# A change to a kernel

A Trainium2 kernel in Tile. Each change is traced through the code before it is run; then its result is given, and at the end why.

## The inputs

From the reference program:

~~~python
D_MODEL = 1024
BATCH = 1
SEQ = 512
DEPTH = 2
MEM_LEN = 256
HEAD_DIM = 64
N_SB_HEADS = 8
N_FOX_HEADS = 8
N_MEM_HEADS = 4
MEM_HEAD_DIM = 128
SB_W = N_SB_HEADS * HEAD_DIM
FOX_W = N_FOX_HEADS * HEAD_DIM
MEM_W = N_MEM_HEADS * MEM_HEAD_DIM
N_BRANCH = 3
IN_W = 3 * SB_W + 3 * FOX_W + N_FOX_HEADS + MEM_W
D_FF = ((8 * D_MODEL // 3 + 127) // 128) * 128
Q_BLOCK = 128
RMS_EPS = 1e-6
kernel_name = 'hybrid_sb_fox_mem_macaron'
_drawn_inputs = setup_inputs
def setup_inputs(seed: int = 0) -> dict:
    key = jax.random.key(seed)
    ks = jax.random.split(key, 32)
    L = DEPTH
    def w(k, shape, fan_in):
        return jax.random.normal(k, shape, jnp.float32) * (fan_in ** -0.5)
    def gain(k, shape):
        return 1.0 + 0.05 * jax.random.normal(k, shape, jnp.float32)
    return {
        'x': jax.random.normal(ks[0], (BATCH, SEQ, D_MODEL), jnp.float32),
        'mem': jax.random.normal(ks[1], (BATCH, MEM_LEN, D_MODEL), jnp.float32),
        'ffn1_pre_g': gain(ks[2], (L, D_MODEL)),
        'ffn1_post_g': gain(ks[3], (L, D_MODEL)),
        'ffn1_w_gate': w(ks[4], (L, D_MODEL, D_FF), D_MODEL),
        'ffn1_w_up': w(ks[5], (L, D_MODEL, D_FF), D_MODEL),
        'ffn1_w_down': w(ks[6], (L, D_FF, D_MODEL), D_FF),
        'mix_pre_g': gain(ks[7], (L, D_MODEL)),
        'mix_post_g': gain(ks[8], (L, D_MODEL)),
        'w_in': w(ks[9], (L, D_MODEL, IN_W), D_MODEL),
        'b_forget': 2.0 + 0.5 * jax.random.normal(ks[10], (L, N_FOX_HEADS), jnp.float32),
        'mem_norm_g': gain(ks[11], (D_MODEL,)),
        'w_mem_kv': w(ks[12], (L, D_MODEL, 2 * MEM_W), D_MODEL),
        'w_gate': w(ks[13], (L, D_MODEL, N_BRANCH * D_MODEL), D_MODEL),
        'b_gate': 0.02 * jax.random.normal(ks[14], (L, N_BRANCH * D_MODEL), jnp.float32),
        'w_br_sb': w(ks[15], (L, SB_W, D_MODEL), SB_W),
        'w_br_fox': w(ks[16], (L, FOX_W, D_MODEL), FOX_W),
        'w_br_mem': w(ks[17], (L, MEM_W, D_MODEL), MEM_W),
        'w_out': w(ks[18], (L, D_MODEL, D_MODEL), D_MODEL),
        'ffn2_pre_g': gain(ks[19], (L, D_MODEL)),
        'ffn2_post_g': gain(ks[20], (L, D_MODEL)),
        'ffn2_w_gate': w(ks[21], (L, D_MODEL, D_FF), D_MODEL),
        'ffn2_w_up': w(ks[22], (L, D_MODEL, D_FF), D_MODEL),
        'ffn2_w_down': w(ks[23], (L, D_FF, D_MODEL), D_FF),
    }
def setup_inputs(seed=0):
    import zlib
    import numpy as np
    out = dict(_drawn_inputs(seed))
    spreads = {}
    factors = {'mem_norm_g': 5.854, 'b_gate': 7.169}
    for name, (base, spread) in spreads.items():
        noise = np.random.default_rng([zlib.crc32(name.encode()), seed]).standard_normal(out[name].shape)
        drawn = base * np.exp(spread * noise) if base else spread * noise
        out[name] = __import__('jax').numpy.asarray(drawn.astype(out[name].dtype))
    for name, factor in factors.items():
        out[name] = (out[name] * factor).astype(out[name].dtype)
    return out
~~~

## The kernel

This version passes the check below. Parts that the changes do not touch are left out, as marked.

~~~python
import math
from contextlib import ExitStack
import concourse.bass as bass
import concourse.tile as tile
from concourse import mybir
from concourse.masks import make_identity
from concourse._compat import with_exitstack
F32 = mybir.dt.float32
F32R = mybir.dt.float32r
BF16 = mybir.dt.bfloat16
AF = mybir.ActivationFunctionType
ALU = mybir.AluOpType
AX = mybir.AxisListType
PSUM = bass.MemoryType.PSUM
P = 128
EPS = 1e-6
@with_exitstack
def kernel_body(
    ctx: ExitStack,
    tc: tile.TileContext,
    x: bass.AP,
    mem: bass.AP,
# ... lines 23 to 45 left out
):
    nc = tc.nc
    _, S, D = x.shape
    M = mem.shape[1]
    L = w_in.shape[0]
    NT = S // P
    ND = D // P
    MT = M // P
    HD = 64
    NP = 4
    NH = 8
    HEAD_ROWS = ((slice(0, HD), slice(HD, P), 0), (slice(HD, P), slice(0, HD), 1))
    NMH = 4
    FF_CHUNKS = (6, 8, 8)
    TRI = (0, 512, 896, 1152)
    TRIW = 1408
    QLO = (0, 128, 256, 256)
    cst = ctx.enter_context(tc.tile_pool(name="cst", bufs=1))
    sb = ctx.enter_context(tc.tile_pool(name="sb", bufs=1))
    ps = ctx.enter_context(tc.tile_pool(name="ps", bufs=1, space=PSUM))
    nc.scalar.preload_act_table_set("natural_log_exp_and_others")
    ident = cst.tile([P, P], F32, name="ident")
    make_identity(nc, ident)
    ident16 = cst.tile([P, P], BF16, name="ident16")
    mean_w = cst.tile([P, P], F32, name="mean_w")
    nc.vector.memset(mean_w[:], 1.0 / D)
    eps_t = cst.tile([P, 1], F32, name="eps_t")
    nc.vector.memset(eps_t[:], EPS)
    one_t = cst.tile([P, 1], F32, name="one_t")
    nc.vector.memset(one_t[:], 1.0)
    negones = cst.tile([P, P], F32R, name="negones")
    negtri = cst.tile([P, P], F32R, name="negtri")
    causal16 = cst.tile([P, P], BF16, name="causal16")
    strict16 = cst.tile([P, P], BF16, name="strict16")
    sel = cst.tile([104, NH], F32R, name="sel")
    def tmp(name):
        return sb.tile([P, S], F32, tag="f32t", bufs=5, name=name)
    BUFS = {"u": 4, "v": 6, "q": 2, "k": 2, "o": 8, "tri": 2, "raw": 2, "rs": 1, "wh": 4, "wl": 4, "f": 4}
    def stile(shape, tag, name, dt=F32R):
        return sb.tile(shape, dt, tag=tag, bufs=BUFS[tag], name=name)
    def blk(tag, name):
        return stile([P, 2, S], tag, name)
    def pbank(tag, name):
        return ps.tile([P, S], F32, tag=tag, bufs=4, name=name)
    gain_srcs = (ffn1_pre_g, ffn1_post_g, mix_pre_g, mix_post_g, ffn2_pre_g, ffn2_post_g)
    LD = L * ND
    gains = cst.tile([P, 6, L, ND], F32, name="gains")
    memg = cst.tile([P, ND], F32, name="memg")
    nbgate = cst.tile([P, L, 3 * ND], F32, name="nbgate")
    bfor = cst.tile([104, L], F32, name="bfor")
    vec0 = cst.tile([LD, P], F32, name="vec0")
    nc.sync.dma_start(vec0[:], gain_srcs[0].rearrange("l (d p) -> (l d) p", p=P))
    def first_gain():
        pt = pbank("z", "vec0_t")
        nc.tensor.transpose(pt[:, 0:LD], vec0[:], ident[0:LD, 0:LD])
        nc.scalar.copy(gains[:, 0].rearrange("p l d -> p (l d)"), pt[:, 0:LD])
# ... lines 102 to 117 left out
    def more_constants():
        nc.vector.tensor_copy(ident16[:], ident[:])
        t0 = tmp("c0")
        nc.vector.memset(t0[:, :P], -1.0)
        nc.vector.tensor_copy(negones[:], t0[:, :P])
        nc.gpsimd.affine_select(out=t0[:, P:2 * P], in_=t0[:, :P], pattern=[[-1, P]], compare_op=ALU.is_ge,
                                fill=0.0, base=0, channel_multiplier=1)
        nc.vector.tensor_copy(negtri[:], t0[:, P:2 * P])
        nc.vector.memset(t0[:, 2 * P:3 * P], 0.0)
        nc.gpsimd.affine_select(out=t0[:, 3 * P:], in_=t0[:, 2 * P:3 * P], pattern=[[-1, P]], compare_op=ALU.is_ge,
                                fill=-1e30, base=0, channel_multiplier=1)
        nc.vector.tensor_copy(causal16[:], t0[:, 3 * P:])
        nc.gpsimd.affine_select(out=t0[:, 3 * P:], in_=t0[:, 2 * P:3 * P], pattern=[[1, P]], compare_op=ALU.is_gt,
                                fill=-1e30, base=0, channel_multiplier=-1)
        nc.vector.tensor_copy(strict16[:], t0[:, 3 * P:])
        t1 = tmp("c1")
        nc.vector.memset(t1[:104, :8], 0.0)
        for c in (0, 32, 64, 96):
            nc.vector.tensor_scalar(t1[c:c + 8, :8], ident[c:c + 8, c:c + 8], -1.0, None, ALU.mult)
        nc.vector.tensor_copy(sel[:], t1[:104, :8])
        nc.vector.memset(bfor[:], 0.0)
        with nc.allow_non_contiguous_dma(reason="small vectors"):
            for c in (0, 32, 64, 96):
                nc.gpsimd.dma_start(bfor[c:c + 8, :], b_forget.rearrange("l h -> h l"))
    HALVES = (slice(0, S // 2), slice(S // 2, S))
    FULL = slice(0, S)
    def halves_of(c):
        return [h for h in HALVES if c.start <= h.start < c.stop]
    def split(h_ap, l_ap, src, scale=None):
        if scale is None:
            nc.scalar.copy(h_ap, src)
            nc.vector.tensor_tensor(l_ap, src, h_ap.bitcast(F32), ALU.subtract)
        else:
            nc.scalar.activation(h_ap, src, AF.Copy, scale=scale)
            nc.vector.scalar_tensor_tensor(l_ap, src, scale, h_ap.bitcast(F32), ALU.mult, ALU.subtract)
    def log1p_exp(t, z, bias=0.0):
        nc.scalar.activation(t, z, AF.Exp, bias=bias)
        nc.vector.tensor_scalar(t, t, 2.0 ** 62, None, ALU.min)
        nc.scalar.activation(t, t, AF.Ln, bias=one_t[:t.shape[0]])
    def sigmoid_neg(t, z, bias):
        log1p_exp(t, z, bias=bias)
        nc.vector.scalar_tensor_tensor(t, z, bias, t, ALU.add, ALU.max)
        nc.scalar.activation(t, t, AF.Exp, scale=-1.0)
    def mm3(pt, lh, ll, rh, rl, start, stop, free=False):
        nc.tensor.matmul(pt, lh, rh, start=start, stop=False, skip_group_check=free)
        nc.tensor.matmul(pt, lh, rl, start=False, stop=False, skip_group_check=free)
        nc.tensor.matmul(pt, ll, rh, start=False, stop=stop, skip_group_check=free)
    def gemm(pt, units, m, act, ks=None):
        last = sum(un.nk for un in units) - 1
        for un in units:
            for k in range(un.nk):
                kk = un.k0 + k
                if ks is not None and kk not in ks:
                    continue
                c = slice(m * P, (m + 1) * P)
                ah, al = act(kk)
                mm3(pt, un.h[:, k, c], un.l[:, k, c], ah, al, kk == 0, kk == last)
                yield 3 * pt.shape[1] * PE_US
    def pair_act(ts):
        return lambda k, c=FULL: (ts[k // 2][:, k % 2, 0, c], ts[k // 2][:, k % 2, 1, c])
    def list_act(ts):
        return lambda k, c=FULL: (ts[k][:, 0, c], ts[k][:, 1, c])
    PE_US = 1 / 2370.0
    class Unit:
        def __init__(self, src, k0, nk, c0, ncol, name, scale=None):
            self.src, self.k0, self.nk, self.c0, self.ncol, self.name, self.scale = src, k0, nk, c0, ncol, name, scale
            self.h = None
        def load(self):
            if self.h is not None:
                return
            shape = [P, self.nk, self.ncol]
            raw = stile(shape, "raw", "raw_" + self.name, F32)
            nc.sync.dma_start(raw[:], self.src[self.k0 * P:(self.k0 + self.nk) * P, self.c0:self.c0 + self.ncol]
                              .rearrange("(k p) c -> p k c", p=P))
            self.h = stile(shape, "wh", "wh_" + self.name)
            self.l = stile(shape, "wl", "wl_" + self.name)
            split(self.h[:], self.l[:], raw[:], scale=self.scale)
    def wpair(src, ktiles, c0, name, scale=None):
        return [Unit(src, k, min(4, ktiles - k), c0, 256, f"{name}_{k}", scale) for k in range(0, ktiles, 4)]
    class Queue:
        AHEAD = 4
        def __init__(self):
            self.jobs, self.at, self.gen, self.hold = [], 0, None, False
        def add(self, units, run):
            self.jobs.append((units, run))
            return len(self.jobs)
        def step(self, limit):
            while True:
                if self.gen is None:
                    if self.at >= limit:
                        return None
                    for un in self.jobs[self.at][0]:
                        un.load()
                    if not self.hold:
                        self.load_ahead()
                    self.gen = self.jobs[self.at][1]()
                for us_ in self.gen:
                    return us_
                self.gen = None
                self.at += 1
        def load_ahead(self):
            ahead, i = 0, self.at + 1
            while i < len(self.jobs) and ahead < self.AHEAD:
                for un in self.jobs[i][0]:
                    un.load()
                    ahead += 1
                i += 1
            self.hold = False
        def until(self, n):
            while self.step(n) is not None:
                pass
        def weave(self, chain, limit):
            t = 0.0
            for kind, us_ in chain:
                if kind == "pe":
                    t += us_
                    continue
                if kind == "load":
                    self.load_ahead()
                    continue
                ready = t + us_
                while t < ready:
                    dt = self.step(limit)
                    t = ready if dt is None else t + dt
    Q = Queue()
    def newton_rstd(r, nt, ms):
        nc.scalar.activation(r, ms, AF.Ln, bias=eps_t[:])
        nc.scalar.activation(r, r, AF.Exp, scale=-0.5)
        nc.vector.scalar_tensor_tensor(nt, ms, EPS, r, ALU.add, ALU.mult)
        nc.vector.scalar_tensor_tensor(nt, nt, -0.5, r, ALU.mult, ALU.mult)
        nc.vector.scalar_tensor_tensor(r, nt, 1.5, r, ALU.add, ALU.mult)
    class Norm:
        def __init__(self, name, tag=None):
            self.name, self.last = name, {}
            self.acc = stile([P, S], tag, "acc_" + name, F32) if tag else tmp("acc_" + name)
        def square(self, d, src, c):
            if d == 0:
                nc.scalar.square(self.acc[:, c], src)
                return
            sq = tmp(f"sq_{self.name}_{d}_{c.start}")
            nc.scalar.square(sq[:, c], src)
            self.accumulate(d, sq[:, c], c)
        def square2(self, i, src, c):
            n = c.stop - c.start
            sq = tmp(f"sq_{self.name}_{i}_{c.start}")
            s2 = sq[:, :2 * n].rearrange("p (e q) -> p e q", e=2)
            nc.scalar.square(s2, src)
            if i == 0:
                nc.gpsimd.tensor_tensor(self.acc[:, c], s2[:, 0], s2[:, 1], ALU.add)
            else:
                for e in range(2):
                    self.accumulate(2 * i + e, s2[:, e], c)
        def accumulate(self, d, sq, c):
            if d == ND - 1:
                self.last[c.start] = sq
            else:
                nc.gpsimd.tensor_tensor(self.acc[:, c], self.acc[:, c], sq, ALU.add)
        def rstd(self, c):
            pt = pbank("z", f"ms_{self.name}_{c.start}")
            nc.tensor.matmul(pt[:, c], mean_w[:], self.acc[:, c], start=True, stop=False)
            nc.tensor.matmul(pt[:, c], mean_w[:], self.last[c.start], start=False, stop=True)
            r = self.acc[:, c]
            newton_rstd(r, tmp(f"nt_{self.name}_{c.start}")[:, c], pt[:, c])
            return r.unsqueeze(1).broadcast_to([P, 2, c.stop - c.start])
    hT = []
    hsave = nc.dram_tensor("hsave", (ND // 2, P, 2, S), F32, kind="Internal").ap()
    def new_h(name):
        hT[:] = [stile([P, 2, S], "o", f"h{name}_{i}", F32) for i in range(ND // 2)]
    def new_f(name):
        return [stile([P, 2, S], "f", f"{name}_{i}", F32) for i in range(ND // 2)]
    class Sub:
        def __init__(self, name, g_post, g_pre, deferred=False):
            self.name, self.g_post, self.g_pre, self.deferred = name, g_post, g_pre, deferred
            self.us, self.turned = [], {}
        def begin(self):
            self.fs, self.nrm = new_f("f" + self.name), Norm("f" + self.name)
        def gained(self, d, c):
            f = self.fs[d // 2][:, d % 2]
            for h in halves_of(c):
                self.nrm.square(d, f[:, h], h)
            nc.scalar.activation(f[:, c], f[:, c], AF.Copy, scale=self.g_post[:, d:d + 1])
        def alloc(self):
            if not self.us:
                self.nxt = Norm("h" + self.name, "rs" if self.deferred else None)
                self.us = [stile([P, 2, 2, S], "u", f"us_{self.name}_{i}") for i in range(ND // 2)]
        def pre_h(self, i, c):
            for e in range(2):
                nc.scalar.activation(self.us[i][:, e, 0, c], hT[i][:, e, c], AF.Copy,
                                     scale=self.g_pre[:, 2 * i + e:2 * i + e + 1])
        def pre_l(self, i, c):
            for e in range(2):
                nc.vector.scalar_tensor_tensor(self.us[i][:, e, 1, c], hT[i][:, e, c],
                                               self.g_pre[:, 2 * i + e:2 * i + e + 1],
                                               self.us[i][:, e, 0, c].bitcast(F32), ALU.mult, ALU.subtract)
        def residual(self, c):
            r = self.nrm.rstd(c)
            for i in range(ND // 2):
                f, h = self.fs[i][:, :, c], hT[i][:, :, c]
                nc.vector.tensor_tensor(f, f, r, ALU.mult)
                nc.vector.tensor_tensor(h, h, f, ALU.add)
                if self.deferred:
                    self.pre_h(i, c)
                    if i > 0:
                        self.pre_l(i - 1, c)
                else:
                    self.nxt.square2(i, h, c)
                    for e in range(2):
                        nc.scalar.activation(f[:, e], h[:, e], AF.Copy, scale=self.g_pre[:, 2 * i + e:2 * i + e + 1])
            if self.deferred:
                self.pre_l(ND // 2 - 1, c)
                for i in range(ND // 2):
                    self.nxt.square2(i, hT[i][:, :, c], c)
        def normed(self, c):
            r = self.nxt.rstd(c)
            for i in range(ND // 2):
                f = self.fs[i][:, :, c]
                nc.vector.tensor_tensor(f, f, r, ALU.mult)
                split(self.us[i][:, :, 0, c], self.us[i][:, :, 1, c], f)
        def token_h(self):
            self.hs = [stile([P, D], "v", f"hs{t}", F32) for t in range(NT)]
            for t in range(NT):
                for hf in range(2):
                    self.turn(hT, t, hf)
                    (nc.scalar.copy if hf else nc.vector.tensor_copy)(self.hs[t][:, hf * S:(hf + 1) * S], self.turned.pop((t, hf))[:])
                    yield 0.45
        def turn(self, src, t, hf):
            pt = self.turned[t, hf] = pbank("z", f"tt{t}_{hf}")
            for e in range(4):
                nc.tensor.transpose(pt[:, e * P:(e + 1) * P], src[2 * hf + e // 2][:, e % 2, t * P:(t + 1) * P], ident[:])
        def finish(self, c):
            tiles = range(c.start // P, c.stop // P)
            yield ("wait", W_RSTD)
            if c == HALVES[0]:
                for t in tiles:
                    self.turn(self.fs, t, 0)
            n = len(tiles)
            pt = pbank("z", f"ms_out{c.start}")
            for i, t in enumerate(tiles):
                for k, sq in enumerate((self.nrm.acc[:, c], self.nrm.last[c.start])):
                    nc.tensor.matmul(pt[:, i:i + 1], sq[:, i * P:(i + 1) * P], mean_w[:, 0:1],
                                     start=(i == 0 and k == 0), stop=(i == n - 1 and k == 1))
            st = sb.tile([P, 2 * n], F32, tag="st4", bufs=4, name=f"rst{c.start}")
            r, nt = st[:, :n], st[:, n:]
            newton_rstd(r, nt, pt[:, :n])
            for hf in range(2):
                for t in tiles:
                    if (t, hf) not in self.turned:
                        self.turn(self.fs, t, hf)
            yield ("pe", 1.5)
            for hf in range(2):
                for i, t in enumerate(tiles):
                    o = self.hs[t][:, hf * S:(hf + 1) * S]
                    nc.vector.scalar_tensor_tensor(o, self.turned.pop((t, hf))[:], r[:, i:i + 1], o, ALU.mult, ALU.add)
                    nc.sync.dma_start(out[0, t * P:(t + 1) * P, hf * S:(hf + 1) * S], o)
            if c == HALVES[0]:
                yield ("wait", 5.0)
                for t in range(c.stop // P, NT):
                    self.turn(self.fs, t, 0)
                yield ("pe", 0.9)
        def factors(self):
            yield ("wait", W_DF0)
            self.nxt.rstd(HALVES[0])
            yield ("pe", 0.9)
            yield ("wait", W_DF1)
            self.nxt.rstd(HALVES[1])
            yield ("pe", 0.9)
        def chain(self, c):
            self.alloc()
            Q.hold = True
            yield ("wait", W_RSTD)
            self.residual(c)
            yield ("load", 0)
            yield ("pe", 0.9)
            if self.deferred:
                if c == HALVES[0]:
                    yield ("wait", W_DF)
                else:
                    yield from self.factors()
                return
            yield ("wait", W_RES)
            self.normed(c)
            yield ("pe", 0.9)
            yield ("wait", W_U)
    W_DF, W_DF0, W_DF1 = 9.0, 4.0, 12.0
    W_RSTD, W_RES, W_U = 2.0, 8.0, 2.5
    def ffn(l, src, wg, wu, wd, dst, name, aside=None):
        hid, st = {}, {}
        tags = ["q"] * 2 + ["k"] * 2 + ["o"] * 4 + ["v"] * 2
        act = lambda k, c=FULL: pair_act(src.us)(k, c)
        def hidden(f, pg, pu):
            s, r = tmp(f"s{name}_{f}"), src.nxt.acc
            nc.vector.tensor_tensor(s[:], pg[:], r[:], ALU.mult)
            nc.scalar.activation(s[:], s[:], AF.Silu)
            nc.vector.tensor_tensor(s[:], pu[:], s[:], ALU.mult)
            nc.gpsimd.tensor_tensor(s[:], s[:], r[:], ALU.mult)
            hid[f] = blk(tags[f % len(tags)], f"hid{name}_{f}")
            split(hid[f][:, 0], hid[f][:, 1], s[:])
            if f == sum(FF_CHUNKS) - 1:
                tc.keep_in_program_order(nc.scalar.preload_act_table_set("natural_log_exp_and_others"))
        def halved(f, ug, uu, half):
            if half == 0:
                st["p"] = [pbank("mm", f"p{x}{name}_{f + m}") for x in "gu" for m in range(2)]
            c = HALVES[half]
            for i, pt in enumerate(st["p"]):
                yield from gemm(pt[:, c], (ug, uu)[i // 2], i % 2, lambda k: act(k, c))
            if half == 1:
                for m in range(2):
                    hidden(f + m, st["p"][m], st["p"][2 + m])
        def gates(f, ug):
            st[f] = [pbank("mm", f"pg{name}_{f + m}") for m in range(2)]
            for m in range(2):
                yield from gemm(st[f][m][:], ug, m, act)
        def ups(f, uu):
            for m in range(2):
                pu = pbank("mm", f"pu{name}_{f + m}")
                yield from gemm(pu[:], uu, m, act)
                hidden(f + m, st[f][m], pu)
        def down_out(ci, d, pt, c):
            if ci == 0 and d == 0:
                dst.begin()
            f = dst.fs[d // 2][:, d % 2, c]
            if ci == 0:
                nc.scalar.copy(f, pt[:, c])
            else:
                nc.vector.tensor_tensor(f, f, pt[:, c], ALU.add)
            if ci == len(FF_CHUNKS) - 1:
                dst.gained(d, c)
        f0, marks = 0, {}
        for ci, nch in enumerate(FF_CHUNKS):
            for f in range(f0, f0 + nch, 2):
                ug = wpair(wg[l], ND, f * P, f"g{name}_{f}")
                uu = wpair(wu[l], ND, f * P, f"u{name}_{f}")
                if f == 0:
                    marks["first_a"] = Q.add(ug + uu, lambda ug=ug, uu=uu: halved(0, ug, uu, 0))
                    marks["first_b"] = Q.add([], lambda ug=ug, uu=uu: halved(0, ug, uu, 1))
                else:
                    Q.add(ug, lambda f=f, ug=ug: gates(f, ug))
                    Q.add(uu, lambda f=f, uu=uu: ups(f, uu))
            if ci == 0 and name == "a0":
                Q.add([], vectors)
            if aside is not None and ci == len(FF_CHUNKS) - 1:
                Q.add([], aside)
            hact = lambda k, c=FULL, f0=f0: (hid[f0 + k][:, 0, c], hid[f0 + k][:, 1, c])
            down(wd[l, f0 * P:(f0 + nch) * P], nch, hact, lambda d, pt, c, ci=ci: down_out(ci, d, pt, c),
                 f"d{name}_{ci}", marks if ci == len(FF_CHUNKS) - 1 else None)
            f0 += nch
        return marks
    def down(w, ktiles, act, emit, name, marks=None, slow_k=None):
        st = {}
        def group(dp, un):
            for m in range(2):
                d = 2 * dp + m
                pt = pbank("mm", f"p{name}_{d}")
                yield from gemm(pt[:], un, m, act)
                emit(d, pt, FULL)
        def late(uns, half):
            if half == 0:
                st["p"] = [pbank("mm", f"p{name}_{ND // 2 + i}") for i in range(4)]
            c = HALVES[half]
            for i, pt in enumerate(st["p"]):
                yield from gemm(pt[:, c], uns[i // 2], i % 2, lambda k: act(k, c))
                emit(ND // 2 + i, pt, c)
        def slow(uns):
            pts = [pbank("mm", f"p{name}_{i}") for i in range(4)]
            for ks in (range(slow_k), range(slow_k, ktiles)):
                for i, pt in enumerate(pts):
                    yield from gemm(pt[:], uns[i // 2], i % 2, act, ks)
                    if ks.stop == ktiles:
                        emit(i, pt, FULL)
        uns = [wpair(w, ktiles, dp * 256, f"{name}_{dp}") for dp in range(ND // 2)]
        if slow_k is not None:
            Q.add(uns[0] + uns[1], lambda: slow(uns[:2]))
        for dp in range(2 if slow_k is not None else 0, 2 if marks is not None else ND // 2):
            Q.add(uns[dp], lambda dp=dp: group(dp, uns[dp]))
        if marks is not None:
            marks["late_a"] = Q.add(uns[2] + uns[3], lambda: late(uns[2:], 0))
            marks["late_b"] = Q.add([], lambda: late(uns[2:], 1))
    mem_rstd = cst.tile([P, MT, 2], F32, name="mem_rstd")
    def mem_norm(l, mn):
        mn[:] = [stile([P, ND, M], "tri", f"mn{l}_{i}") for i in range(2)]
        raws = []
        for t in range(MT):
            raw = stile([P, D], "v", f"mraw{l}_{t}", F32)
            nc.sync.dma_start(raw[:], mem[0, t * P:(t + 1) * P, :])
            if l == 0:
                ss = mem_rstd[:, t]
                nc.scalar.activation(mn[t][:, 0:D // M], raw[:].rearrange("p (a b) -> p a b", b=M), AF.Square,
                                     accum_out=ss[:, 0:1])
                nc.vector.tensor_scalar(ss[:, 0:1], ss[:, 0:1], 1.0 / D, EPS, ALU.mult, ALU.add)
                nc.scalar.activation(ss[:, 1:2], ss[:, 0:1], AF.Ln)
                nc.scalar.activation(ss[:, 1:2], ss[:, 1:2], AF.Exp, scale=-0.5)
                nc.vector.tensor_scalar(ss[:, 0:1], ss[:, 0:1], ss[:, 1:2], None, ALU.mult)
                nc.vector.tensor_scalar(ss[:, 0:1], ss[:, 0:1], ss[:, 1:2], None, ALU.mult)
                nc.vector.tensor_scalar(ss[:, 0:1], ss[:, 0:1], -0.5, 1.5, ALU.mult, ALU.add)
                nc.vector.tensor_scalar(ss[:, 1:2], ss[:, 1:2], ss[:, 0:1], None, ALU.mult)
            nc.vector.tensor_scalar(raw[:], raw[:], mem_rstd[:, t, 1:2], None, ALU.mult)
            raws.append(raw)
        yield 0.0
        for i in range(ND // 2):
            pt = pbank("z", f"mt{l}_{i}")
            for j in range(2):
                for t in range(MT):
                    nc.tensor.transpose(pt[:, j * M + t * P:j * M + (t + 1) * P],
                                        raws[t][:, (2 * i + j) * P:(2 * i + j + 1) * P], ident[:])
            for j in range(2):
                d = 2 * i + j
                src = pt[:, j * M:(j + 1) * M]
                nc.scalar.activation(mn[0][:, d], src, AF.Copy, scale=memg[:, d:d + 1])
                nc.vector.scalar_tensor_tensor(mn[1][:, d], src, memg[:, d:d + 1],
                                               mn[0][:, d].bitcast(F32), ALU.mult, ALU.subtract)
            yield 0.45
    def mem_kv(l, mn, ks, vs):
        mact = lambda k: (mn[0][:, k], mn[1][:, k])
        def keys(c, un):
            kt = stile([P, 2, 2, M], "v", f"mk{l}_{c}")
            for m in range(2):
                pt = pbank("mm", f"pmk{l}_{c}_{m}")
                yield from gemm(pt[:, :M], un, m, mact)
                split(kt[:, 0, m], kt[:, 1, m], pt[:, :M])
            ks.append(kt)
        def values(c, un):
            vt = stile([P, 2, MT, 256], "v", f"mv{l}_{c}")
            pt = yield from vproj(un, mact, range(MT), f"pmv{l}_{c}")
            split(vt[:, 0].rearrange("p t c -> p (t c)"), vt[:, 1].rearrange("p t c -> p (t c)"), pt[:])
            vs.append(vt)
        for c in range(2):
            un = wpair(w_mem_kv[l], ND, c * 256, f"mk{l}_{c}")
            Q.add(un, lambda c=c, un=un: keys(c, un))
        for c in range(2):
            un = wpair(w_mem_kv[l], ND, 512 + c * 256, f"mv{l}_{c}")
            last = Q.add(un, lambda c=c, un=un: values(c, un))
        return last
# ... lines 550 to 563 left out
    def tri_tile(name):
        t = stile([P, 2, TRIW], "tri", name)
        nc.gpsimd.memset(t[:, :, TRI[3]:TRI[3] + P].bitcast(F32), 0.0)
        return t
    def attend(pv, j, vts, pj, tri, ot, name):
        r, rl, _ = HEAD_ROWS[j]
        for kt in range(NT):
            lo = QLO[kt]
            v = vts[kt // 2][:, 2 * (kt % 2) + pj, 2 * j:2 * j + 2, :].rearrange("p e c -> p (e c)")
            for part in range(2):
                nc.tensor.matmul(pv[:, lo:], v, tri[:, part, TRI[kt]:TRI[kt] + S - lo], start=(kt == 0 and part == 0),
                                 stop=(kt == NT - 1 and part == 1), skip_group_check=True)
        s = tmp("s" + name)
        nc.scalar.copy(s[r], pv[rl])
        nc.vector.tensor_tensor(s[r], pv[r], s[r], ALU.add)
        split(ot[r, 0], ot[r, 1], s[r])
    def stick_head(q, k, vts, pj, j, ot, name):
# ... lines 581 to 603 left out
        yield ("pe", 1.5)
        yield ("wait", W_SB0)
        wt = tri_tile("w" + name)
        for kt in order:
# ... lines 608 to 623 left out
        yield ("pe", 2.0)
        yield ("wait", W_SB1)
        attend(pbank("mm", "pv" + name), j, vts, pj, wt, ot, name)
        yield ("pe", 1.2)
    def fox_head(q, k, vts, pj, j, hd, cs, ot, name):
# ... lines 629 to 631 left out
        for i in range(NT):
# ... lines 633 to 640 left out
            st = sb.tile([P, 2], F32, tag="st", bufs=8, name=f"st{name}_{i}")
# ... lines 642 to 647 left out
        yield ("pe", 2.6)
        yield ("wait", W_FX0)
        tri = tri_tile("pt" + name)
        for kt in range(NT):
# ... lines 652 to 657 left out
        yield ("pe", 1.1)
        yield ("wait", W_FX1)
        attend(pbank("mm", "pv" + name), j, vts, pj, tri, ot, name)
        yield ("pe", 1.2)
    def mem_head(q, ks, vs, hd, ot, name):
        scale = P ** -0.5
        pts = []
        for i2 in range(NT // 2):
# ... lines 666 to 672 left out
            st = sb.tile([P, 4], F32, tag="st4", bufs=4, name=f"st{name}_{i2}")
            p = tmp(f"p{name}_{i2}")
            nc.vector.tensor_reduce(st[:, 0:2], pz[:].rearrange("p (e m) -> p e m", e=2), AX.X, ALU.max, negate=True)
            nc.vector.tensor_scalar(st[:, 0:2], st[:, 0:2], scale, None, ALU.mult)
            for e in range(2):
                c = slice(e * M, (e + 1) * M)
                nc.scalar.activation(p[:, c], pz[:, c], AF.Exp, bias=st[:, e:e + 1], scale=scale,
                                     accum_out=st[:, 2 + e:3 + e])
            nc.vector.reciprocal(st[:, 2:4], st[:, 2:4])
# ... lines 682 to 684 left out
            pts.append(p)
        yield ("pe", 1.3)
        yield ("wait", W_MM0)
        tri = stile([P, 2, TRIW], "tri", "pt" + name)
        for kt in range(MT):
            pt = pbank("z", f"pt{name}_{kt}")
# ... lines 691 to 693 left out
            c = slice(kt * S, (kt + 1) * S)
            split(tri[:, 0, c], tri[:, 1, c], pt[:])
        yield ("pe", 0.9)
        yield ("wait", W_MM1)
        pv = pbank("mm", "pv" + name)
        for kt in range(MT):
            c = slice(kt * S, (kt + 1) * S)
            vc = slice((hd % 2) * P, (hd % 2 + 1) * P)
            v = vs[hd // 2]
            mm3(pv[:], v[:, 0, kt, vc], v[:, 1, kt, vc], tri[:, 0, c], tri[:, 1, c], kt == 0, kt == MT - 1)
        split(ot[:, 0], ot[:, 1], pv[:])
        yield ("pe", 1.3)
    W_SB0, W_SB1 = 7.0, 7.0
    W_FX0, W_FX1 = 6.0, 5.0
    W_MM0, W_MM1 = 4.0, 3.5
    def forget_cumsum(l, act, holder):
        raw = sb.tile([P, ND, NH], F32, tag="wfr", bufs=1, name=f"wfr{l}")
        with nc.allow_non_contiguous_dma(reason="eight columns"):
            nc.sync.dma_start(raw[:], w_in[l, :, 3072:3080].rearrange("(k p) c -> p k c", p=P))
        wf = [stile([P, ND, 104], "v", f"wf{l}_{i}") for i in range(2)]
        for i in range(2):
            nc.vector.memset(wf[i][:].bitcast(F32), 0.0)
        for c in (0, 32, 64, 96):
            split(wf[0][:, :, c:c + 8], wf[1][:, :, c:c + 8], raw[:])
        pt = pbank("mm", f"pfl{l}")
        for k in range(ND):
            mm3(pt[:104], wf[0][:, k], wf[1][:, k], *act(k), k == 0, k == ND - 1)
            yield 3 * S * PE_US
        a, b = tmp(f"fa{l}"), tmp(f"fb{l}")
        nc.vector.tensor_scalar(b[:104], pt[:104], bfor[:, l:l + 1], -1.0, ALU.add, ALU.mult)
        log1p_exp(a[:104], b[:104])
        nc.vector.tensor_tensor(a[:104], b[:104], a[:104], ALU.max)
        nc.vector.tensor_tensor_scan(b[:104], one_t[:104].broadcast_to([104, S]), a[:104], 0.0, ALU.mult, ALU.subtract)
        cs = sb.tile([104, S], F32R, tag="cs", bufs=1, name=f"cs{l}")
        nc.vector.tensor_copy(cs[:], b[:104])
        for c in (32, 96):
            nc.vector.tensor_tensor(cs[c:c + 8], b[c:c + 8], cs[c:c + 8].bitcast(F32), ALU.subtract)
        holder["cs"] = cs
    def mixing(l, src, ks, vs, dst):
        act = lambda k, c=FULL: pair_act(src.us)(k, c)
        st, marks = {}, {}
        def q_mem(uns, half):
            if half == 0:
                st["p"] = [pbank("mm", f"pqm{l}_{i}") for i in range(NMH)]
            c = HALVES[half]
            for i, pt in enumerate(st["p"]):
                yield from gemm(pt[:, c], uns[i // 2], i % 2, lambda k: act(k, c))
            if half == 1:
                st["qm"] = [blk("qk"[i % 2], f"qm{l}_{i}") for i in range(NMH)]
                for i in range(NMH):
                    split(st["qm"][i][:, 0], st["qm"][i][:, 1], st["p"][i][:])
        def v_half(br, c, un):
            for i in range(NT // 2):
                vt = stile([P, 4, 4, HD], "v", f"v{l}_{br}_{c}_{i}")
                st.setdefault(("v", br, c), []).append(vt)
                pt = yield from vproj(un, act, (2 * i, 2 * i + 1), f"pv{l}_{br}_{c}_{i}")
                split(vt[:, :, 0:4:3, :], vt[:, :, 1:3, :], pt[:].rearrange("p (a e c) -> p a e c", a=4, e=2))
        def proj(key, un, scale):
            nm = f"{key[0]}{l}_{key[1]}_{key[2]}"
            pt = pbank("mm", "p" + nm)
            yield from gemm(pt[:], [un], 0, act)
            if key[0] == "q":
                t = st[key] = blk("q", nm)
                for r, ro, j in HEAD_ROWS:
                    split(t[r, j], t[ro, j], pt[r], scale=scale)
            else:
                t = st[key] = stile([P, 3, S], "k", nm)
# ... lines 761 to 763 left out
        def project(br, p):
            base = br * 1536
            if p % 2 == 0:
                un = wpair(w_in[l], ND, base + 1024 + p * P, f"v{l}_{br}_{p}")
                Q.add(un, lambda: v_half(br, p // 2, un))
            for x, off, scale in (("q", 0, 0.125), ("k", 512, None)):
                un1 = Unit(w_in[l], 0, ND, base + off + p * P, P, f"{x}{l}_{br}_{p}")
                marks[br, p] = Q.add([un1], lambda x=x, un1=un1, scale=scale: proj((x, br, p), un1, scale))
# ... lines 772 to 810 left out
        def out_emit(d, pt, c):
            if d == 0:
                dst.begin()
                new_h(f"m{l}")
                for i in range(ND // 2):
                    nc.sync.dma_start(hT[i][:], hsave[i])
            nc.scalar.copy(dst.fs[d // 2][:, d % 2, c], pt[:, c])
            dst.gained(d, c)
        down(w_out[l], ND, lambda k, c=FULL: list_act(st["ms"])(k, c), out_emit, f"wo{l}", marks, slow_k=6)
        def run():
# ... lines 821 to 824 left out
            def mems():
                gens = [mem_head(st["qm"][i], ks, vs, i, st["o", 2][i], f"m{l}_{i}") for i in range(NMH)]
                def part(g):
                    for kind, us_ in g:
                        yield (kind, us_)
                        if kind == "wait":
                            return
                yield from part(gens[0])
                for i in range(NMH):
                    if i + 1 < NMH:
                        yield from ((k_, u_) for k_, u_ in part(gens[i + 1]) if k_ == "pe")
                    yield from gens[i]
            Q.weave(mems(), marks[0, 0])
            for br in range(2):
                st["o", br] = [blk("o", f"o{l}_{br}_{p}") for p in range(NP)]
                for p in range(NP):
                    Q.until(marks[br, p])
                    q, k = st.pop(("q", br, p)), st.pop(("k", br, p))
                    vt = st["v", br, p // 2]
                    for j in range(2):
                        nm = f"{'sf'[br]}{l}_{p}_{j}"
                        ot = st["o", br][p]
                        if br == 0:
                            head = stick_head(q, k, vt, p % 2, j, ot, nm)
                        else:
                            head = fox_head(q, k, vt, p % 2, j, 2 * p + j, st["cs"], ot, nm)
                        Q.weave(head, marks["m", br, p])
                Q.until(marks["m", br, NP - 1])
        marks["run"] = run
        return marks
    LAYERS = range(L)
    kvs = [([], []) for _ in LAYERS]
    subs = [Sub("x", None, gains[:, 0, 0], True)]
    for l in LAYERS:
        subs.append(Sub(f"a{l}", gains[:, 1, l], gains[:, 2, l]))
        subs.append(Sub(f"b{l}", gains[:, 3, l], gains[:, 4, l], True))
        subs.append(Sub(f"c{l}", gains[:, 5, l], gains[:, 0, l + 1] if l < L - 1 else None, l < L - 1))
    def start(sub, half):
        c = HALVES[half]
        for t in range(2 * half, 2 * half + 2):
            ts_ = slice(t * P, (t + 1) * P)
            for hf in range(2):
                pt = pbank("z", f"xt{t}_{hf}")
                for e in range(4):
                    d = 4 * hf + e
                    nc.tensor.transpose(pt[:, e * P:(e + 1) * P], xraw[t][:, d * P:(d + 1) * P], ident[:])
                for i in range(2):
                    nc.vector.tensor_copy(hT[2 * hf + i][:, :, ts_],
                                          pt[:, i * 256:(i + 1) * 256].rearrange("p (e q) -> p e q", e=2))
            yield ("pe", 0.9)
        if half == 0:
            first_gain()
        for i in range(ND // 2):
            sub.pre_h(i, c)
            sub.pre_l(i, c)
        for i in range(ND // 2):
            sub.nxt.square2(i, hT[i][:, :, c], c)
        if half == 1:
            yield from sub.factors()
    def boundary(sub, before, now, after):
        Q.until(before["late_a"])
        Q.weave(sub.chain(HALVES[0]), now)
        Q.until(before["late_b"])
        Q.weave(sub.chain(HALVES[1]), after)
    new_h("x")
    subs[0].alloc()
    xraw = [stile([P, D], "v", f"xraw{t}", F32) for t in range(NT)]
    mc = None
    for l in LAYERS:
        i, mn = 3 * l, []
        ma = ffn(l, subs[i], ffn1_w_gate, ffn1_w_up, ffn1_w_down, subs[i + 1], f"a{l}",
                 lambda l=l, mn=mn: mem_norm(l, mn))
        kv_end = mem_kv(l, mn, *kvs[l])
        mb = mixing(l, subs[i + 1], *kvs[l], subs[i + 2])
        if l == 0:
            for half in range(2):
                for t in range(2 * half, 2 * half + 2):
                    nc.sync.dma_start(xraw[t][:], x[0, t * P:(t + 1) * P, :])
                for un in Q.jobs[0][0][2 * half:2 * half + 2]:
                    un.load()
                Q.weave(start(subs[0], half), ma["first_b"])
            more_constants()
        else:
            boundary(subs[i], mc, mc["late_b"], ma["first_b"])
        boundary(subs[i + 1], ma, kv_end, mb["first_a"])
        mb["run"]()
        mc = ffn(l, subs[i + 2], ffn2_w_gate, ffn2_w_up, ffn2_w_down, subs[i + 3], f"c{l}",
                 subs[i + 3].token_h if l == L - 1 else None)
        boundary(subs[i + 2], mb, mb["late_b"], mc["first_b"])
    Q.until(mc["late_a"])
    Q.weave(subs[-1].finish(HALVES[0]), mc["late_b"])
    Q.until(mc["late_b"])
    for step in subs[-1].finish(HALVES[1]):
        pass
_INS = ['x', 'mem', 'ffn1_pre_g', 'ffn1_post_g', 'ffn1_w_gate', 'ffn1_w_up', 'ffn1_w_down',
        'mix_pre_g', 'mix_post_g', 'w_in', 'b_forget', 'mem_norm_g', 'w_mem_kv', 'w_gate', 'b_gate',
        'w_br_sb', 'w_br_fox', 'w_br_mem', 'w_out',
        'ffn2_pre_g', 'ffn2_post_g', 'ffn2_w_gate', 'ffn2_w_up', 'ffn2_w_down']
def kernel(**inputs):
    import numpy as _np
    import concourse.bacc as _bacc
    from concourse.bass_utils import run_bass_kernel_spmd as _run
    nc = _bacc.Bacc("TRN2", target_bir_lowering=False, num_devices=1)
    arrays, args = {}, []
    for name in _INS:
        a = _np.ascontiguousarray(inputs[name])
        arrays[f"in_{name}_dram"] = a
        args.append(nc.dram_tensor(f"in_{name}_dram", a.shape, mybir.dt.from_np(a.dtype), kind="ExternalInput").ap())
    args.append(nc.dram_tensor("out_0_dram", (1, 512, 1024), F32, kind="ExternalOutput").ap())
    with tile.TileContext(nc) as tc:
        kernel_body(tc, *args)
    r = _run(nc, [arrays], core_ids=[0])
    return r.results[0]["out_0_dram"]
~~~

## The check

Each version is built for the chip and then run in the instruction-level simulator with its race detector on. The run must end, and the outputs must be finite and agree with the reference within bounds. A version can fail by a data race, a semaphore race, a deadlock, NaN or inf, wrong values, a read of memory that it has not written, or a refusal by the build. The simulator fills memory that was never written with NaN and refuses most reads of bytes that still belong to an earlier tile. Tile gives a tile its slot at its first write; tiles of one tag take their slots in the order in which the code first writes them, while other ready work may be reordered; a deadlock over slots is found when the kernel is built.

## Change 1, to the kernel above

~~~diff
--- before.py
+++ after.py
@@ -180,6 +180,7 @@
     PE_US = 1 / 2370.0
     class Unit:
         def __init__(self, src, k0, nk, c0, ncol, name, scale=None):
+            self.tags = ("wh", "wl")
             self.src, self.k0, self.nk, self.c0, self.ncol, self.name, self.scale = src, k0, nk, c0, ncol, name, scale
             self.h = None
         def load(self):
@@ -189,9 +190,13 @@
             raw = stile(shape, "raw", "raw_" + self.name, F32)
             nc.sync.dma_start(raw[:], self.src[self.k0 * P:(self.k0 + self.nk) * P, self.c0:self.c0 + self.ncol]
                               .rearrange("(k p) c -> p k c", p=P))
-            self.h = stile(shape, "wh", "wh_" + self.name)
-            self.l = stile(shape, "wl", "wl_" + self.name)
-            split(self.h[:], self.l[:], raw[:], scale=self.scale)
+            if isinstance(self.tags, str):
+                both = stile([P, 2] + shape[1:], self.tags, "w_" + self.name)
+                self.h, self.l = both[:, 0], both[:, 1]
+            else:
+                self.h = stile(shape, self.tags[0], "wh_" + self.name)[:]
+                self.l = stile(shape, self.tags[1], "wl_" + self.name)[:]
+            split(self.h, self.l, raw[:], scale=self.scale)
     def wpair(src, ktiles, c0, name, scale=None):
         return [Unit(src, k, min(4, ktiles - k), c0, 256, f"{name}_{k}", scale) for k in range(0, ktiles, 4)]
     class Queue:
@@ -215,9 +220,9 @@
                     return us_
                 self.gen = None
                 self.at += 1
-        def load_ahead(self):
+        def load_ahead(self, n=AHEAD):
             ahead, i = 0, self.at + 1
-            while i < len(self.jobs) and ahead < self.AHEAD:
+            while i < len(self.jobs) and ahead < n:
                 for un in self.jobs[i][0]:
                     un.load()
                     ahead += 1
@@ -233,7 +238,7 @@
                     t += us_
                     continue
                 if kind == "load":
-                    self.load_ahead()
+                    self.load_ahead(us_)
                     continue
                 ready = t + us_
                 while t < ready:
@@ -311,6 +316,11 @@
                                                self.us[i][:, e, 0, c].bitcast(F32), ALU.mult, ALU.subtract)
         def residual(self, c):
             r = self.nrm.rstd(c)
+            yield ("pe", 0.9)
+            yield ("wait", W_R0)
+            if not self.deferred and c == HALVES[1]:
+                self.nxt.rstd(HALVES[0])
+                yield ("pe", 0.9)
             for i in range(ND // 2):
                 f, h = self.fs[i][:, :, c], hT[i][:, :, c]
                 nc.vector.tensor_tensor(f, f, r, ALU.mult)
@@ -319,20 +329,23 @@
                     self.pre_h(i, c)
                     if i > 0:
                         self.pre_l(i - 1, c)
+                        self.nxt.square2(i - 1, hT[i - 1][:, :, c], c)
                 else:
                     self.nxt.square2(i, h, c)
                     for e in range(2):
                         nc.scalar.activation(f[:, e], h[:, e], AF.Copy, scale=self.g_pre[:, 2 * i + e:2 * i + e + 1])
+                yield ("wait", W_PAIR)
             if self.deferred:
-                self.pre_l(ND // 2 - 1, c)
-                for i in range(ND // 2):
-                    self.nxt.square2(i, hT[i][:, :, c], c)
+                i = ND // 2 - 1
+                self.pre_l(i, c)
+                self.nxt.square2(i, hT[i][:, :, c], c)
         def normed(self, c):
-            r = self.nxt.rstd(c)
+            r = self.nxt.acc[:, c].unsqueeze(1).broadcast_to([P, 2, c.stop - c.start])
             for i in range(ND // 2):
                 f = self.fs[i][:, :, c]
                 nc.vector.tensor_tensor(f, f, r, ALU.mult)
                 split(self.us[i][:, :, 0, c], self.us[i][:, :, 1, c], f)
+                yield ("wait", W_NPAIR)
         def token_h(self):
             self.hs = [stile([P, D], "v", f"hs{t}", F32) for t in range(NT)]
             for t in range(NT):
@@ -385,22 +398,24 @@
             self.alloc()
             Q.hold = True
             yield ("wait", W_RSTD)
-            self.residual(c)
-            yield ("load", 0)
-            yield ("pe", 0.9)
-            if self.deferred:
-                if c == HALVES[0]:
-                    yield ("wait", W_DF)
-                else:
-                    yield from self.factors()
-                return
-            yield ("wait", W_RES)
-            self.normed(c)
-            yield ("pe", 0.9)
-            yield ("wait", W_U)
-    W_DF, W_DF0, W_DF1 = 9.0, 4.0, 12.0
-    W_RSTD, W_RES, W_U = 2.0, 8.0, 2.5
-    def ffn(l, src, wg, wu, wd, dst, name, aside=None):
+            yield from self.residual(c)
+            if c == HALVES[0]:
+                yield ("load", 4)
+            elif self.deferred:
+                yield from self.factors()
+                yield ("load", 2)
+            else:
+                yield from self.normed(HALVES[0])
+                yield ("load", 4)
+                yield ("wait", W_RES)
+                self.nxt.rstd(HALVES[1])
+                yield ("pe", 0.9)
+                yield ("wait", W_N0)
+                yield from self.normed(HALVES[1])
+    W_DF0, W_DF1 = 0.0, 4.0
+    W_R0, W_PAIR, W_N0, W_NPAIR = 4.0, 1.6, 1.5, 1.3
+    W_RSTD, W_RES = 2.0, 2.0
+    def ffn(l, src, wg, wu, wd, dst, name, spare, aside=None):
         hid, st = {}, {}
         tags = ["q"] * 2 + ["k"] * 2 + ["o"] * 4 + ["v"] * 2
         act = lambda k, c=FULL: pair_act(src.us)(k, c)
@@ -448,6 +463,9 @@
                 ug = wpair(wg[l], ND, f * P, f"g{name}_{f}")
                 uu = wpair(wu[l], ND, f * P, f"u{name}_{f}")
                 if f == 0:
+                    marks["early"] = ug + uu
+                    for un, place in zip(ug + uu, ("tri", "tri", (spare, spare), (spare, spare))):
+                        un.tags = place
                     marks["first_a"] = Q.add(ug + uu, lambda ug=ug, uu=uu: halved(0, ug, uu, 0))
                     marks["first_b"] = Q.add([], lambda ug=ug, uu=uu: halved(0, ug, uu, 1))
                 else:
@@ -712,7 +730,7 @@
             nc.sync.dma_start(raw[:], w_in[l, :, 3072:3080].rearrange("(k p) c -> p k c", p=P))
         wf = [stile([P, ND, 104], "v", f"wf{l}_{i}") for i in range(2)]
         for i in range(2):
-            nc.vector.memset(wf[i][:].bitcast(F32), 0.0)
+            nc.gpsimd.memset(wf[i][:].bitcast(F32), 0.0)
         for c in (0, 32, 64, 96):
             split(wf[0][:, :, c:c + 8], wf[1][:, :, c:c + 8], raw[:])
         pt = pbank("mm", f"pfl{l}")
@@ -881,9 +899,12 @@
             sub.nxt.square2(i, hT[i][:, :, c], c)
         if half == 1:
             yield from sub.factors()
-    def boundary(sub, before, now, after):
+    def boundary(sub, before, after, early=()):
+        Q.until(before["late_a"] - 1)
+        for un in early:
+            un.load()
         Q.until(before["late_a"])
-        Q.weave(sub.chain(HALVES[0]), now)
+        Q.weave(sub.chain(HALVES[0]), before["late_b"])
         Q.until(before["late_b"])
         Q.weave(sub.chain(HALVES[1]), after)
     new_h("x")
@@ -892,7 +913,7 @@
     mc = None
     for l in LAYERS:
         i, mn = 3 * l, []
-        ma = ffn(l, subs[i], ffn1_w_gate, ffn1_w_up, ffn1_w_down, subs[i + 1], f"a{l}",
+        ma = ffn(l, subs[i], ffn1_w_gate, ffn1_w_up, ffn1_w_down, subs[i + 1], f"a{l}", "v",
                  lambda l=l, mn=mn: mem_norm(l, mn))
         kv_end = mem_kv(l, mn, *kvs[l])
         mb = mixing(l, subs[i + 1], *kvs[l], subs[i + 2])
@@ -905,12 +926,12 @@
                 Q.weave(start(subs[0], half), ma["first_b"])
             more_constants()
         else:
-            boundary(subs[i], mc, mc["late_b"], ma["first_b"])
-        boundary(subs[i + 1], ma, kv_end, mb["first_a"])
+            boundary(subs[i], mc, ma["first_b"], ma["early"])
+        boundary(subs[i + 1], ma, kv_end)
         mb["run"]()
-        mc = ffn(l, subs[i + 2], ffn2_w_gate, ffn2_w_up, ffn2_w_down, subs[i + 3], f"c{l}",
+        mc = ffn(l, subs[i + 2], ffn2_w_gate, ffn2_w_up, ffn2_w_down, subs[i + 3], f"c{l}", "o",
                  subs[i + 3].token_h if l == L - 1 else None)
-        boundary(subs[i + 2], mb, mb["late_b"], mc["first_b"])
+        boundary(subs[i + 2], mb, mc["first_b"], mc["early"])
     Q.until(mc["late_a"])
     Q.weave(subs[-1].finish(HALVES[0]), mc["late_b"])
     Q.until(mc["late_b"])
~~~

### Trace

1. The diff, hunk by hunk.
- `Unit`: gains `tags`; a string tag gives one [P, 2, nk, ncol] tile for h and l, a pair gives two tiles.
- `load_ahead(n)` and `weave`: the look-ahead count comes from the yield.
- `residual`, `normed`: now generators. `nxt.rstd(HALVES[0])` moves into the second half's `residual`, `normed` reads `nxt.acc`, and the deferred `square2` calls interleave.
- `chain`: for non-deferred subs both `normed` calls move to half 1.
- `ffn`: the first gate units go to "tri", "tri", the first up units to `spare` ("v" for ffn1, "o" for ffn2).
- `forget_cumsum`: the memset moves to GpSimd.
- `boundary`: loads `early` units before `late_a`; the half-0 limit is `before["late_b"]`. For `subs[i + 1]` the half-1 limit is `kv_end`, where it was `mb["first_a"]`.

2. Space and operands. A gate unit has nk = 4, ncol = 256, so `both` is 2·4·256·4 = 8192 bytes, below the tri tile's 2·1408·4 = 11264. An up tile is 4096 bytes, equal to `blk` in "o" and to [P, D] in "v", so no tag grows. `both[:, 0]` is [P, 4, 256] in F32R, which suits `un.h[:, k, c]`. The GpSimd memset targets SBUF through a bitcast to F32, so GpSimd's lack of PSUM access does not matter. `n=AHEAD` resolves inside the class body.

3. Does any consumer of `us` get traced before `normed` writes it? Only subs a0 and a1 are non-deferred. `Q.add` returns the job count, so `until(mark)` runs through the marked job.
- Half 0: limit `ma["late_b"]`, so only the late(1) down job interleaves.
- Half 1: limit `kv_end`, so only keys and values jobs interleave; these read `mn`.
- `mb["run"]()` starts after `weave` has exhausted the chain, by which time both `normed` calls have been traced.

Lines 821 to 824 of `run` are left out. The printed order puts every write of `us` before `q_mem`.

4. Is `nxt.acc[:, c]` the rstd when `normed` reads it? `rstd` sets `r = self.acc[:, c]` and Newton writes into it.
- Half 0: `square2` over i = 0..3 fills acc and `last[0]` in chain(0). `self.nxt.rstd(HALVES[0])` runs early in chain(1), and `normed(HALVES[0])` follows.
- Half 1: `self.nxt.rstd(HALVES[1])` stands before `normed(HALVES[1])`.

`fs[:, :, H0]` keeps g·h until then, because `residual(H1)` writes only H1 columns. Values hold.

5. Slots of "f32t" (bufs 5), non-deferred sub. Long-lived tiles:
- A = `nrm.acc`, read until residual(H1) ends.
- B = `nxt.acc`, first written at `square2(0)` of H0.
- C = `nxt.last[0]`, now held until `nxt.rstd(HALVES[0])` in chain(1).
- D = `nrm.last[256]`, written in late(1) at d = 7.

The peak comes at `self.nrm.rstd(H1)`: A, B, C, D plus `nt` makes 5, which fits. D frees after the two matmuls in any case. While late(1) interleaves with chain(0), its squares for d = 4..6 are transient. Each square2 tile but the last, which is C, frees after GpSimd adds into B, and at `square2(0)` the set is A, sq, B and possibly D. After `nxt.rstd(H0)` C is free, and `last[256]` of nxt takes its place. The keys and values code printed uses no `tmp`. The count never passes 5.

6. The deferred subs. `nxt.acc` sits in "rs" (1 slot), as before. `square2(i - 1)` reads `hT[i - 1]` after its add on trip i − 1; trips 1..3 cover i − 1 = 0..2 and the tail covers 3, so `last[c.start]` is set. In chain(1) the tiles A, `nxt.last[0]`, `nxt.last[256]` and a transient make 4. New yields let halved(0) and halved(1) interleave, with limit `first_b`.

7. Can halved(0, …, 1) be traced before `us[:, H1]` is written? In chain(H1) the waits are W_RSTD 2.0, W_R0 4.0 and four W_PAIR of 1.6.
- Each gemm step is 3·256/2370 = 0.324 µs, and halved(0) has 4·8 = 32 steps, 10.4 µs in all.
- Wait 2.0 takes 7 steps (2.27). Wait 4.0 takes 13 steps (4.21), total 20.
- Each wait of 1.6 takes 5 steps (1.62). After trip i = 0 the total is 25, after i = 1 it is 30.
- After i = 2, steps 31 and 32 finish half 0, and `step` goes on to the job `first_b`, since `at` = first_b − 1 is below the limit `mc["first_b"]`.

8. What halved(1) reads at that point. Three steps run, for kk = 0, 1, 2, reading `us[0]` (e = 0, 1) and `us[1]` (e = 0), both h and l, on H1. After trip i = 2, `pre_h` is traced for 0..2 and `pre_l` for 0..1, so these are written.
- After trip i = 3, `pre_h` 0..3 and `pre_l` 0..2 are traced, and five more steps run: kk = 3..7.
- kk = 6 and 7 read `us[3][:, e, 1, H1]` as `al` in the second matmul of `mm3`.
- `self.pre_l(i, c)` for i = 3 stands after the loop, so it is traced after that last `yield ("wait", W_PAIR)`.

9. Recount of the starting point. `Q.until(before["late_b"])` leaves `gen` empty and `at` on job `first_a`. For b0, `ffn` "c0" adds its jobs directly after the mixing's `late_b`, so the first step is kk = 0 of halved(0).
- `gemm` emits the matmuls and then yields `3 * pt.shape[1] * PE_US`, with `pt[:, c]` 256 wide: 768/2370 = 0.32405.
- 2.0/0.32405 = 6.17 gives 7, 4.0/0.32405 = 12.3 gives 13, and 1.6/0.32405 = 4.94 gives 5.
- The "pe" yield moves only `t`, and `ready` is set from the new `t`.
- The total is 7 + 13 + 4·5 = 40 steps = 32 + 8, so kk = 0..7 of the first bank on H1 are traced.

The H1 low part of `us[3]` has no earlier writer under that name; only H0 was written in chain(0). Tile records the later `pre_l` as a write after this read, so the matmul reads bytes left by the slot's earlier tile. This holds first at boundary b0, and again at c0 and b1.

10. Slots for the early units.
- "tri": at b0 the head tiles are finished. At c0 the `mn` pair of layer 1 is written later, in ffn a1's aside. Both slots are free.
- "v" at layer 0: `xraw0`, `xraw1` and two gate units in "tri" come first, then `xraw2`, `xraw3` and four up tiles need 8 writes against 6 slots. `xraw0` and `xraw1` free after start(0), which does not depend on them. halved(0) interleaves only on waits, which arrive in `factors`.
- "o" at b0: 4 up tiles plus the 4 `hT` make 8. The old contents depend on `merge`, which is left out.
- "v" at c0: `hid` tiles f = 18, 19 are still read by late, and 2 + 4 = 6 fits.

The printed lines show no cycle.

11. Weighing. The riskiest remaining item is a slot deadlock over "o" or "wh", which the build would meet first, but the printed counts fit. The read in steps 8 and 9 is fixed by trace order and occurs on every schedule. The forecast is a refused read of `us_b0_3`'s H1 low part, which still holds an earlier tile's data.

Verdict before the run: it reads memory that it has not written, or goes out of bounds (chance of passing: 6 in 100).

### Result

The version read memory that it had not written, or went out of bounds.

~~~text
RuntimeError: Attempt to read data for sbuf tensor us_b0_3_7950 (id: 889) accessed memory that's potentially conflicting with
  - us_a0_3_2775 (line 85, id: 329)
~~~

## Trying a fix

Steps 8 and 9 found this: `us_b0_3_7950` (id 889) is the tile read before its last `pre_l`, and `us_a0_3_2775` (line 85, id 329) is the earlier tile of tag "u". The last pair's low part must be traced before the final `W_PAIR` wait.

~~~diff
--- before.py
+++ after.py
@@ -331,4 +331,7 @@
                         self.pre_l(i - 1, c)
                         self.nxt.square2(i - 1, hT[i - 1][:, :, c], c)
+                    if i == ND // 2 - 1:
+                        self.pre_l(i, c)
+                        self.nxt.square2(i, hT[i][:, :, c], c)
                 else:
                     self.nxt.square2(i, h, c)
@@ -336,8 +339,4 @@
                         nc.scalar.activation(f[:, e], h[:, e], AF.Copy, scale=self.g_pre[:, 2 * i + e:2 * i + e + 1])
                 yield ("wait", W_PAIR)
-            if self.deferred:
-                i = ND // 2 - 1
-                self.pre_l(i, c)
-                self.nxt.square2(i, hT[i][:, :, c], c)
         def normed(self, c):
             r = self.nxt.acc[:, c].unsqueeze(1).broadcast_to([P, 2, c.stop - c.start])
~~~

After trip 2, 35 steps reach only kk = 2, while both parts are written up to kk = 3. The last wait now finds all of `us`. `factors` adds 13 steps, 53 of 64, so `hidden` still follows both `nxt.rstd` calls. No `tmp` changes its order, so slot counts stay as built. The same cure serves c0 and b1. The remaining risk is a later fault around the early units or left-out lines, which the stopped run never reached. Chance of passing: 88 in 100.

The patched version passed the check.

The pass confirms the cause and shows no second fault; the patched version was not run on a chip. The patch cures the fault: the last pair's `pre_l` is traced before the wait that releases its readers. It gives up no part of the change. The order still rests on counted waits, with room for one kk after trip 2. Boundaries c0 and b1 share `residual`, so they need no separate edit.

## Why change 1 failed

Tile orders accesses as they are traced, so each part of `us[:, H1]` must be written, in trace order, before the step of the job `first_b` that reads it. Before the change the same limit was safe, because `self.residual(c)` ran whole after only 7 steps.

By the code a chip would multiply a0's stale low parts too; the size of that error is not run.

The trace in hindsight. Steps 7 to 9 decided it; 7, 13, 4·5 and 40 = 32 + 8 recount correctly.

Step 3, "Only subs a0 and a1 are non-deferred", is false: c1 has `l < L - 1` false too, though it runs `finish`, never `chain`. Step 5, "possibly D" at `square2(0)`, is false: that call is traced after 20 steps of late(1), D after 32. Step 1, "both `normed` calls move to half 1", is false for one of them: `normed(HALVES[1])` already ran there, and only `normed(HALVES[0])` moves; nothing rests on it.

Step 3 rested on left-out lines of `run`, step 5 on `vproj`, step 10 on `merge`. The failing version built, which closes the slot doubts of steps 5 and 10. It stopped at b0, so its repeats at c0 and b1 were not reached; the patched version mends them through the same `residual` and passed.

To carry over. When new yields are put inside a producer that a queue interleaves with other jobs, count the steps those yields release and check whether the queue's limit lets a consumer be traced before the producer's write of a part that the consumer reads.
